# A change to a kernel

A Trainium2 kernel in Tile. Each change is traced through the code before it is run; then its result is given, and at the end why.

## The inputs

From the reference program:

~~~python
D_MODEL = 1024
BATCH = 1
SEQ = 512
DEPTH = 2
N_HEADS = 16
HEAD_DIM = D_MODEL // N_HEADS
D_FF = -(-8 * D_MODEL // (3 * 256)) * 256
N_A_LAYERS = DEPTH // 2
N_B_LAYERS = DEPTH - N_A_LAYERS
BLOCK = 128
ROPE_THETA = 10000.0
NORM_EPS = 1e-6
DILATED_BRANCHES = ((128, 1), (512, 4), (2048, 16))
DEPTH_2 = 1
HG_HEADS = 4
HG_KDIM = 128
HG_VDIM = 128
HG_KWIDTH = HG_HEADS * HG_KDIM
HG_WIDTH = HG_HEADS * HG_VDIM
DA_HEADS = 4
DA_HEAD_DIM = 64
DA_WIDTH = DA_HEADS * 2 * DA_HEAD_DIM
MIX_WIDTH = HG_WIDTH + DA_WIDTH
IN_SIZES = (HG_KWIDTH, HG_KWIDTH, HG_WIDTH, HG_WIDTH, DA_WIDTH, DA_WIDTH, DA_WIDTH)
IN_WIDTH = sum(IN_SIZES)
D_FF_2 = -(-8 * D_MODEL // (3 * 256)) * 256
CHUNK = 64
Q_BLOCK = 128
EPS = 1e-6
N_MOD = 6
_drawn_inputs = setup_inputs
def setup_inputs(seed=0):
    out = dict(first_inputs(seed))
    for name, value in second_inputs(seed + 1).items():
        if name != "x":
            out[name + "_2"] = value
    return out
def setup_inputs(seed=0):
    import zlib
    import numpy as np
    out = dict(_drawn_inputs(seed))
    spreads = {}
    factors = {'norm_mix': 3.272,
     'norm_kv': 8.0,
     'norm_ffn': 2.922,
     'norm_final': 2.708,
     'b_ada_2': 4.443,
     'norm1_w_2': 7.539,
     'hgrn_gnorm_w_2': 8.0,
     'diff_lambda_k1_2': 4.634,
     'diff_lambda_q2_2': 64.0,
     'diff_lambda_k2_2': 64.0,
     'diff_subln_w_2': 64.0,
     'norm2_w_2': 8.0,
     'final_norm_w_2': 7.678}
    for name, (base, spread) in spreads.items():
        noise = np.random.default_rng([zlib.crc32(name.encode()), seed]).standard_normal(out[name].shape)
        drawn = base * np.exp(spread * noise) if base else spread * noise
        out[name] = __import__('jax').numpy.asarray(drawn.astype(out[name].dtype))
    for name, factor in factors.items():
        out[name] = (out[name] * factor).astype(out[name].dtype)
    return out
~~~

## The kernel

This version passes the check below. Parts that the changes do not touch are left out, as marked.

~~~python
import math
from contextlib import ExitStack
import numpy as np
import concourse.bass as bass
import concourse.tile as tile
from concourse import mybir
from concourse._compat import with_exitstack
FT = mybir.dt.float32
FR = mybir.dt.float32r
U8 = mybir.dt.uint8
I32 = mybir.dt.int32
AF = mybir.ActivationFunctionType
OP = mybir.AluOpType
P = 128
T = 512
D = 1024
KT = 8
NTB = 4
FF = 2816
NF = FF // P
HALF = NF // 2
EPS = 1e-6
NEG = -(2.0 ** 100)
UNIT = 16
LATE = 2
ORDER_IN = (("f", 0), ("a", 0), ("va", 0), ("vh", 0), ("f", 1), ("a", 1), ("a", 2), ("f", 2), ("a", 3), ("f", 3),
            ("g", 0), ("g", 1), ("g", 2), ("g", 3))
ORDER2 = (4, 5, 0, 1, 6, 2, 7, 3)
LAT = 0.2
DMALAT = 1.6
RAWBUFS = 2
QKBUFS = 2
VZBUFS = 2
AHEAD = -0.1
POOLK = 2
SLACK = 5.0
SLACKD = 1.0
FORCE = 3
WARM = 9
VEC = {}
# ... lines 41 to 46 left out
NVEC = _o
CST = {"tri": 0, "nones": 1, "mask0": 2, "ident": 3}
def weight_plan():
    tiles = []
    gains = {}
    def gain(name, width, i0):
        for hu in range(i0 // 8, len(tiles) // 8):
            gains[hu] = (name, width)
    def form_a(name, m_list, nk=KT, k0=0, c0=0):
        for m in m_list:
            for k in range(nk):
                tiles.append((name, (k0 + k) * P, c0 + m * P))
    def pair_k(name, ca, cb):
        wide_k((name, ca), (name, cb))
    def wide_k(*cols):
        for k in range(KT):
            for name, c in cols:
                tiles.append((name, k * P, c))
    def out_proj(name, order):
        for ks in (order[:KT - LATE], order[KT - LATE:]):
            for m in range(KT):
                for k in ks:
                    tiles.append((name, k * P, m * P))
    def ffn(g, u, d, wide=False):
        for half in range(2):
            for f in range(half * HALF, (half + 1) * HALF):
                if wide and f == 0:
                    wide_k((g, 0), (u, 0), (g, P))
                    continue
                if not wide or f != 1:
                    form_a(g, [f])
                form_a(u, [f])
            form_a(d, range(8), nk=HALF, k0=half * HALF)
# ... lines 80 to 117 left out
PLAN, GAINS = weight_plan()
NTILES = len(PLAN)
NUNITS = -(-NTILES // UNIT)
LNEXP = "natural_log_exp_and_others"
SILU = "silu_and_others"
SIGMOID = "sigmoid_and_others"
TABLES = {AF.Exp: LNEXP, AF.Ln: LNEXP, AF.Silu: SILU, AF.Sigmoid: SIGMOID}
class Pool:
    def __init__(self, core, pool):
        self.core, self.pool, self.rings = core, pool, {}
    def tile(self, shape, dtype, name, bufs=1, tag=None):
        t = self.pool.tile(shape, dtype, name=name, tag=tag or name, bufs=bufs)
        ring = self.rings.setdefault(tag or name, [])
        ring.append(t.tensor.name)
        if len(ring) > bufs:
            self.core.inherit(t.tensor.name, ring[-1 - bufs])
        return t
class Core:
    def __init__(self, nc):
        self.nc = nc
        self.pe_t = 0.0
# ... lines 139 to 148 left out
    def _span(self, ap):
        w = ap.ap[0][0]
        lo = ap.offset % w
        hi = lo + 1 + sum(s * (n - 1) for s, n in tuple(ap.ap)[1:])
        name = ap.tensor.name
        if ap.space == bass.MemoryType.PSUM:
            lo, hi = lo // 512 * 512, -(-hi // 512) * 512
        return name, lo, hi
    def inherit(self, name, old):
        t = [max(w, r) for _, _, w, r, _, _ in self.spans.pop(old, [])]
        if t:
            self.spans[name] = [(0, 1 << 30, 0.0, max(t), None, None)]
# ... lines 161 to 173 left out
    def _done(self, eng, outs, ins, t):
        for aps, write in ((ins, False), (outs, True)):
            for ap in aps:
                name, lo, hi = self._span(ap)
                kept = [e for e in self.spans.get(name, ()) if not (lo <= e[0] and e[1] <= hi and (write or e[4] is None
                                                                     and e[3] < t))]
                if not write:
                    kept = [e for e in kept if not (e[0] == lo and e[1] == hi and e[4] is None and e[5] == eng)]
                kept.append((lo, hi, t, 0.0, eng, None) if write else (lo, hi, 0.0, t, None, eng))
                self.spans[name] = kept
    def _run(self, eng, cost, outs, ins):
        t = max(getattr(self, eng), self._ready(eng, outs, ins)) + cost
        setattr(self, eng, t)
        self._done(eng, outs, ins, t + LAT)
        return t + LAT
    def mm(self, out, lhsT, rhs, start, stop, n=512, group=True):
        self.nc.tensor.matmul(out, lhsT, rhs, start=start, stop=stop, skip_group_check=not group)
        n = max(n, 16)
        cost = max(n / 600.0, 0.213) if rhs.dtype == FT else max(n / 2400.0, 0.105)
        return self._run("pe_t", cost + 0.003, [out], [lhsT, rhs])
    def tr(self, out, in_, ident):
        self.nc.tensor.transpose(out, in_, ident)
        return self._run("pe_t", 0.108, [out], [in_])
    def act(self, out, in_, func, n=512, **kw):
        need = TABLES.get(func)
        if need and need != self.table:
            self.preload(need)
        self.nc.scalar.activation(out, in_, func, **kw)
        aps = [kw[k] for k in ("scale", "bias") if k in kw and not isinstance(kw[k], float)]
        outs = [out] + ([kw["accum_out"]] if "accum_out" in kw else [])
        src = 0.05 if in_.space == bass.MemoryType.PSUM else 0.095
        return self._run("act_t", n / 1200.0 + src + (0.09 if aps else 0.0) + 0.09 * (len(outs) - 1), outs, [in_] + aps)
    def preload(self, name):
        if self.table == name:
            return
        self.table = name
        if name != SIGMOID:
            self.nc.scalar.preload_act_table_set(name)
        self.act_t = max(self.act_t, self.pe_t) + 1.28
    def _dve(self, n, rate, outs, ins):
        return self._run("dve_t", n / rate + 0.065 if n > 16 else 0.2, outs, ins)
    def tt(self, out, a, b, op, n=512):
        self.nc.vector.tensor_tensor(out, a, b, op)
        return self._dve(n, 960.0, [out], [a, b])
    def ptt(self, out, a, b, op, n=512):
        self.nc.gpsimd.tensor_tensor(out, a, b, op)
        return self._run("pool_t", n / 480.0 + 0.1, [out], [a, b])
    def ts(self, out, a, s1, s2, op0, op1=None, n=512, fast=True):
        if op1 is None:
            self.nc.vector.tensor_scalar(out, a, s1, None, op0)
        else:
            self.nc.vector.tensor_scalar(out, a, s1, s2, op0, op1)
        aps = [x for x in (s1, s2) if x is not None and not isinstance(x, (int, float))]
        return self._dve(n + (125 if aps and n > 16 else 0), 1920.0 if fast else 960.0, [out], [a] + aps)
    def stt(self, out, a, s, b, op0, op1, n=512):
        self.nc.vector.scalar_tensor_tensor(out, a, s, b, op0, op1)
        return self._dve(n + (0 if isinstance(s, float) else 58), 960.0, [out],
                         [a, b] + ([] if isinstance(s, float) else [s]))
    def ttr(self, out, a, b, s, first, op0, op1, acc, n=512):
        self.nc.vector.tensor_tensor_reduce(out, a, b, s, first, op0, op1, acc)
        return self._dve(n, 960.0, [out, acc], [a, b])
    def where(self, out, mask, a, n=512):
        self.nc.vector.copy_predicated(out, mask, a)
        return self._dve(n, 960.0, [out], [a, mask, out])
    def recip(self, out, a):
        self.nc.vector.reciprocal(out, a)
        return self._dve(16, 960.0, [out], [a])
    def copy(self, out, a, n=512):
        self.nc.vector.tensor_copy(out, a)
        return self._dve(n, 960.0, [out], [a])
    def dma(self, out, a, kb, sbuf=False):
        self.nc.sync.dma_start(out, a)
        t = max(self.dma_t, self._ready("dma_t", [out], [a] if sbuf else []) + 1.4, self.pe_t + 1.4) + kb / 360.0
        self.dma_t = t
        self._done("dma_t", [out], [a] if sbuf else [], t + DMALAT)
        return t + DMALAT
    def now(self):
        return self.pe_t + LAT
    def there(self, *aps):
        t = self._ready("pe_t", (), aps)
        if t > self.pe_t:
            yield t
    def clear(self, *aps):
        t = self._ready("pe_t", aps, ())
        while t > self.pe_t:
            yield t
            t = self._ready("pe_t", aps, ())
    def set(self, flag, t=0.0):
        self.flags[flag] = t
    def get(self, *flags):
        for f in flags:
            if f not in self.flags:
                yield f
        t = max(self.flags[f] for f in flags)
        if t > self.pe_t:
            yield t
    def alloc(self, n=1):
        if len(self.free) < n:
            yield lambda: len(self.free) >= n
        got, self.free = self.free[:n], self.free[n:]
        t = max((max(e[2], e[3]) for b in got for e in self.spans.get(self.psum, ()) if e[0] <= b * 512 < e[1]),
                default=0.0)
        if t > self.pe_t:
            yield t
        return got
    def reserve(self, banks):
        self.held = [b for b in banks if b not in self.free]
        self.free = [b for b in self.free if b not in banks]
    def release(self, banks):
        self.free += [b for b in banks if b not in self.held]
        self.held = [b for b in self.held if b not in banks]
    def spawn(self, gen, prio=10):
        th = [prio, len(self.threads), gen, None, 0.0]
        self.threads.append(th)
# ... lines 288 to 314 left out
def kernel_body(ctx: ExitStack, tc, wst, wada, xT, vec, cst, rope, bias1, alibi, hmask, out):
    nc = tc.nc
    E = Core(nc)
    ctx.enter_context(tc.manual_schedule())
    persist = ctx.enter_context(tc.tile_pool(name="persist", bufs=1))
    wpool = Pool(E, ctx.enter_context(tc.tile_pool(name="wpool", bufs=1)))
    tmp = Pool(E, ctx.enter_context(tc.tile_pool(name="tmp", bufs=1)))
    psum = ctx.enter_context(tc.tile_pool(name="psum", bufs=1, space=bass.MemoryType.PSUM))
    ps = psum.tile([P, 8, 512], FT, name="ps")
    E.psum = ps.tensor.name
    h = persist.tile([P, KT, T], FT, name="h")
    persist.tile([P, 40], FT, name="gap0")
    xh = persist.tile([P, KT, T], FR, name="xh")
    xl = persist.tile([P, KT, T], FR, name="xl")
    vt = persist.tile([P, NVEC], FT, name="vt")
    cr = persist.tile([P, 4, P], FR, name="cr")
    ones = persist.tile([P, 1], FT, name="ones")
    epst = persist.tile([P, 1], FT, name="eps")
    mod = persist.tile([P, 48], FT, name="mod")
    sc = persist.tile([P, KT], FT, name="sc")
    acc = persist.tile([P, T], FT, name="acc")
    acc2 = persist.tile([P, T], FT, name="acc2")
    rb = persist.tile([P, T], FT, name="rb")
    rc = persist.tile([P, 4, NTB], FT, name="rc")
    gv = persist.tile([P, 64], FT, name="gv")
    persist.tile([P, 88], FT, name="gap1")
    def V(name, k=0, n=1):
        o, _ = VEC[name]
        return vt[:, o + k:o + k + n]
    ident = cr[:, CST["ident"], :].bitcast(FT)
    def C(name):
        return cr[:, CST[name], :]
    raw, half_hi, half_lo, highs, lows = {}, {}, {}, {}, {}
    state = {"loaded": 0, "prepped": 0, "i": 0}
    NHALF = -(-NTILES // 8)
    def load_unit():
        u = state["loaded"]
        t = wpool.tile([P, UNIT * P], FT, name="wraw", bufs=RAWBUFS)
        n = min(UNIT, NTILES - u * UNIT) * P
        E.dma(t[:, 0:n], wst[u, :, 0:n], n / 2)
        raw[u] = t
        state["loaded"] += 1
    quiet, by_hand = [], {0, 1, 2, 3}
    def raise_(hu):
        out, a, w, v, op, args = highs[hu].pop(0)
        d = E.act(out, a, AF.Copy, n=w) if v is None else E.act(out, a, AF.Copy, scale=v, n=w)
        lows[hu].append((d, op, args, w))
    def lower(hu):
        _, op, args, w = lows[hu].pop(0)
        op(*args, n=w)
# ... lines 365 to 379 left out
    def flush(hu):
        if hu in by_hand:
            return
        while highs.get(hu):
            raise_(hu)
        while lows.get(hu):
            lower(hu)
    def load_ahead():
        while state["loaded"] < NUNITS:
            old = 2 * (state["loaded"] - RAWBUFS)
            if any(x >= state["prepped"] or highs[x] or lows[x] for x in range(max(old, 0), old + 2)):
                break
            load_unit()
    def prep_half(split=1):
# ... lines 394 to 397 left out
        src = raw[u][:, b * 1024:b * 1024 + n]
        hi = wpool.tile([P, 1024], FR, name="whi", bufs=3)
        lo = wpool.tile([P, 1024], FR, name="wlo", bufs=3)
# ... lines 401 to 431 left out
    def take(n):
        i = state["i"]
        state["i"] += n
        return i
    def skip_to_unit():
        state["i"] = -(-state["i"] // UNIT) * UNIT
    HALVES = (slice(0, T // 2), slice(T // 2, T))
    FULL = slice(0, T)
    def xs(k):
        return xh[:, k, :], xl[:, k, :]
    def mm3(o, w, x, first, last, n=T):
        E.mm(o, w[0], x[0], first, False, n=n)
        E.mm(o, w[0], x[1], False, False, n=n)
        E.mm(o, w[1], x[0], False, last, n=n)
    def frees(flag):
        return lambda k: E.set(f"{flag}{k}", E.now())
    def gemm_a(bank, i0, x=xs, nk=KT, stride=1, look=2, top=NHALF - 1, cols=FULL, hook=None, need=None, ks=None):
        n = cols.stop - cols.start
        ks = ks or range(nk)
# ... lines 451 to 460 left out
    def gemm_wide(banks, i0, hook=None, need=None, wide=False, halves=None):
        ny = len(banks)
        for t, cols in enumerate(halves or (FULL,)):
            top = (i0 + ny * KT - 1) // 8 if halves and not t else NHALF - 1
            for k in range(KT):
# ... lines 466 to 476 left out
                yield
    def split_hi(k, gain=None):
        if gain is None:
            return E.act(xh[:, k, :], h[:, k, :], AF.Copy)
        return E.act(xh[:, k, :], h[:, k, :], AF.Copy, scale=V(gain, k))
    def split_lo(k, gain=None):
        if gain is None:
            return E.tt(xl[:, k, :], h[:, k, :], xh[:, k, :].bitcast(FT), OP.subtract)
        return E.stt(xl[:, k, :], h[:, k, :], V(gain, k), xh[:, k, :].bitcast(FT), OP.mult, OP.subtract)
    def square(a, k, gain=None, c=FULL):
        n = c.stop - c.start
        if k == 0 and a is not None:
            q = a[:, c]
        elif n == T:
            q = tmp.tile([P, T], FT, name="sq", bufs=2)
        else:
            q = tmp.tile([P, n], FT, name="sqh", bufs=4)
        if gain is None:
            return q, E.act(q, h[:, k, c], AF.Square, n=n)
        return q, E.act(q, h[:, k, c], AF.Square, scale=V(gain, k), n=n)
    SPLIT = {"L2": KT - 2, "Z": KT - 2}
    tail = {}
    def update(m, bank, tag, x=True, gain=None, scale=None, gain2=None, after=None, t=None):
        c = FULL if t is None else HALVES[t]
        n = c.stop - c.start
# ... lines 502 to 509 left out
        if x and after is None:
            d1 = split_hi(m, gain)
            yield d1
            d1 = split_lo(m, gain)
            E.set(f"{tag}x{m}", d1)
        if tag == "F2":
# ... lines 516 to 519 left out
            if m < KT - 2:
# ... lines 521 to 524 left out
                yield from E.get(f"F2e{i - 1}")
                yield E.tt(q, q, tail["F2q", t], OP.add, n=n)
                E.set(f"F2c{i - 1}")
            if m > 1:
# ... lines 529 to 535 left out
        if last and t:
            yield from E.get(f"{tag}s")
        q, d = square(acc, m, c=c)
        if gain2:
            q2, d2 = square(acc2, m, gain2, c)
# ... lines 541 to 545 left out
        if m:
            d = E.tt(acc[:, c], acc[:, c], q, OP.add, n=n)
        if gain2:
            yield d2
            if m:
                d = E.tt(acc2[:, c], acc2[:, c], q2, OP.add, n=n)
        E.set(f"{tag}a{m}" + ("" if t is None else f"_{t}"), d)
        if x and after is not None:
            yield from E.get(f"{after}{m}")
            d1 = split_hi(m, gain)
            yield d1
            d1 = split_lo(m, gain)
            E.set(f"{tag}x{m}", d1)
    ALL = tuple(range(NTB))
    BLOCKS = ((0, 1), (2, 3))
    def col_sums(src, bank, tbs=ALL, c0=0, first=True, s0=0):
        for tb in tbs:
            E.mm(ps[:, bank, c0 + tb:c0 + tb + 1], src[:, tb * P - s0:(tb + 1) * P - s0], ones, first, True, n=16,
                 group=False)
            first = False
    def newton(dst, y, m, n):
        t = tmp.tile([P, 2, n], FT, name="nw", bufs=4)
        E.stt(t[:, 0], y, -0.5, m, OP.mult, OP.mult, n=4)
        E.tt(t[:, 1], t[:, 0], y, OP.mult, n=4)
        return E.stt(dst, t[:, 1], 1.5, y, OP.add, OP.mult, n=4)
    def rsqrt_cols(dst, m, n=NTB):
        t = tmp.tile([P, 2, n], FT, name="rs", bufs=4)
        yield E.act(t[:, 0], m, AF.Ln, n=4)
        yield E.act(t[:, 1], t[:, 0], AF.Exp, scale=-0.5, n=4)
        yield newton(dst, t[:, 1], m, n)
    def rstd_bank(dst, bank, width, tbs=ALL):
        n = len(tbs)
        src = ps[:, bank, tbs[0]:tbs[0] + n]
        m = tmp.tile([P, n], FT, name="ms", bufs=4)
        t = tmp.tile([P, 2, n], FT, name="rs", bufs=4)
        d = E.act(t[:, 0], src, AF.Ln, scale=1.0 / width, bias=epst, n=4)
        E.ts(m, src, 1.0 / width, EPS, OP.mult, OP.add, n=4)
        yield d
        yield E.act(t[:, 1], t[:, 0], AF.Exp, scale=-0.5, n=4)
        yield newton(dst, t[:, 1], m, n)
    def rstd_cols(dst, src, bank, width, tbs=ALL):
        col_sums(src, bank, tbs)
        yield E.now()
        yield from rstd_bank(dst, bank, width, tbs)
    def bcast(src, bank, tbs=ALL):
        for i, tb in enumerate(tbs):
            E.tr(ps[:, bank, tb * P:(tb + 1) * P], src[:, i:i + 1].to_broadcast([P, P]), ident)
    def norm(tag, cols, banks=None, table=None, gate=None):
        yield from E.get(f"{tag}a{KT - 1}")
        if gate:
            yield from E.get(gate)
        b = banks or (yield from E.alloc())
        preload()
        yield from rstd_cols(rc[:, 0], acc, b[0], D)
        if table:
            preload(table)
        E.set(cols, E.pe_t)
        bcast(rc[:, 0], b[0])
        yield E.now()
        E.set(f"{tag}rb", E.act(rb, ps[:, b[0], :], AF.Copy))
        if banks is None:
            E.release(b)
    def preload(name=LNEXP):
        E.preload(name)
    KEYS = (((1, 0), (3, 384)), ((2, 0),), ((0, 0),))
    QRYS = (((2, 0), (0, 384)), ((1, 0),), ((3, 0),))
    GW = (512, 256, 512)
    KPOS = {j: (g, c0) for g, bl in enumerate(KEYS) for j, c0 in bl}
    ZB = ((0, 1), (2,), (3, 4))
    ROWS = (slice(0, 64), slice(64, 128))
    def zv(g, hd, c0, c1):
        if g == 1:
            return ps[:, 2, hd * 256 + c0:hd * 256 + c1]
        return ps[:, ZB[g][hd], c0:c1]
    def zview(g):
        if g == 1:
            return ps[:, 2, :].rearrange("p (hd n) -> p hd n", hd=2)
        return ps[:, ZB[g][0]:ZB[g][0] + 2, :]
    def make_pad(pool):
        t = pool.tile([P, 2, P], FR, name="pad")
        nc.gpsimd.memset(t.bitcast(FT), 0.0)
        return t
    def fill_pad(pad, rows):
        for hd in range(2):
            E.act(pad[ROWS[hd], hd, :], rows(hd), AF.Copy, n=P)
    PASSES = ((0, 0), (0, 1), (1, 0))
    def split_two(t, lo, src, scale):
        for hd in range(2):
            r = ROWS[hd]
            E.act(t[r, hd, :], src[r, :], AF.Copy, scale=scale)
        for hd in range(2):
            r = ROWS[hd]
            a, b = src[r, :], t[r, hd, :].bitcast(FT)
            yield E._ready("dve_t", (), (b,)) - AHEAD
            E.stt(lo(hd), a, scale, b, OP.mult, OP.subtract)
    def stacked(pool, name, src, bufs=1, scale=1.0):
        t = pool.tile([P, 2, T], FR, name=name + "st", bufs=bufs)
        yield from split_two(t, lambda hd: t[ROWS[1 - hd], hd, :], src, scale)
        return t
    def doubled(pool, name, src, bufs=1, scale=1.0):
        t = pool.tile([P, 2, T], FR, name=name + "hh", bufs=bufs)
        lo = pool.tile([P, T], FR, name=name + "lo", bufs=bufs)
        yield from split_two(t, lambda hd: lo[ROWS[hd], :], src, scale)
        return t, lo
    def double(t):
        for hd in range(2):
            d = E.dma(t[ROWS[1 - hd], hd, :].bitcast(FT), t[ROWS[hd], hd, :].bitcast(FT), 128, sbuf=True)
        return d
    def place(t, src, other):
        for hd in range(2):
            d = E.dma(t[ROWS[hd ^ other], hd, :].bitcast(FT), src[ROWS[hd], :], 128, sbuf=True)
        return d
    def stacked_by_dma(pool, name, src, hi, bufs):
        t = pool.tile([P, 2, T], FR, name=name + "st", bufs=bufs)
        yield E.act(hi.bitcast(FR), src, AF.Copy)
        place(t, hi, 0)
        yield E.tt(src.bitcast(FR), src, hi, OP.subtract)
        return t, place(t, src, 1)
    def doubled_by_dma(pool, name, src, hi, bufs):
        t = pool.tile([P, 2, T], FR, name=name + "hh", bufs=bufs)
        lo = pool.tile([P, T], FR, name=name + "lo", bufs=bufs)
        yield E.act(hi.bitcast(FR), src, AF.Copy)
        place(t, hi, 0)
        d = place(t, hi, 1)
        E.tt(lo, src, hi, OP.subtract)
        return (t, lo), d
    def out_operand(tag, o, flags, xfree, order=tuple(range(KT))):
        def add_k(k):
            yield from E.get(*flags[k], f"{xfree}{k}")
            yield E.act(xh[:, k, :], o[:, k, :], AF.Copy)
            E.set(f"{tag}k{k}", E.tt(xl[:, k, :], o[:, k, :], xh[:, k, :].bitcast(FT), OP.subtract))
        for k in order:
            E.spawn(add_k(k), 5)
    def out_proj(tag, upd, order=tuple(range(KT)), scale=None, halves=None):
        def partial(m, b):
            yield E.now()
            if scale is None:
                E.tt(h[:, m, :], ps[:, b, :], h[:, m, :], OP.add)
            else:
                E.stt(h[:, m, :], ps[:, b, :], scale(m), h[:, m, :], OP.mult, OP.add)
            E.release([b])
        early, late = order[:KT - LATE], order[KT - LATE:]
# ... lines 688 to 702 left out
        for t, cols in enumerate(halves or (FULL,)):
# ... lines 704 to 719 left out
    def ffn(tag, pool, explicit, upd, split=False):
        ph = [pool.tile([P, T], FR, name=f"ph{i}") for i in range(HALF)]
        pl = [pool.tile([P, T], FR, name=f"pl{i}") for i in range(HALF)]
        def act_chain(half, f, bg, bu):
            if half:
                yield from E.get(f"{tag}d{f}")
            s = pool.tile([P, T], FT, name="fs", bufs=2)
# ... lines 727 to 729 left out
            else:
                yield from E.get(f"{tag}rb")
                g = pool.tile([P, T], FT, name="fg", bufs=2)
                u = pool.tile([P, T], FT, name="fu", bufs=2)
# ... lines 734 to 774 left out
    for u in range(2):
        raw[u] = wpool.tile([P, UNIT * P], FT, name="wraw", bufs=RAWBUFS)
# ... lines 777 to 793 left out
    def evac_v(tag, pool, p, bank, vz, keep=False):
        yield from E.get(f"{tag}0rb")
        f = pool.tile([P, T], FT, name="vT", bufs=2)
# ... lines 797 to 807 left out
        t = vz[p] = pool.tile([P, NTB, 4, 64], FR, name="vz", bufs=VZBUFS)
        z = ps[:, b[0], :].rearrange("p (j hd e) -> p j hd e", j=NTB, hd=2)
        hi = t[:, :, 0:4:3, :]
# ... lines 811 to 815 left out
        def evac(bank):
            yield E.now()
            r, x = slice(hd * 64, hd * 64 + 64), slice(64 - hd * 64, 128 - hd * 64)
            yield E.act(o[r, p, :], ps[x, bank, :], AF.Copy)
            d = E.tt(o[r, p, :], ps[r, bank, :], o[r, p, :], OP.add)
            E.release([bank])
            E.set(f"{tag}o{p}_{hd}", d)
# ... lines 823 to 834 left out
    def attention0(pool):
        o = pool.tile([P, KT, T], FT, name="o")
        vz, pad = {}, make_pad(pool)
        qk = {}
        def evac_qk(p, which, bank, scale, keep=False):
            yield from E.get("A0rb", *([f"Af{which}{p - 1}"] if p else []))
            f = pool.tile([P, T], FT, name="qkf", bufs=2)
            d = E.stt(f, ps[:, bank, :], scale, rb, OP.mult, OP.mult)
            E.release([] if keep else [bank])
            if keep:
# ... lines 845 to 850 left out
            hi = pool.tile([P, T], FT, name="hin")
# ... lines 852 to 860 left out
        def first_hook(k):
            if k == 2:
                prep_half(split=2)
            for kk in range(3) if k == 0 else range(k + 2, min(k + 3, KT)):
# ... lines 865 to 871 left out
                for ks in (kk - 1, kk)[0:1 + (kk == KT - 1)] if kk else ():
                    q, d = square(acc, ks)
                    if ks:
                        d = E.tt(acc, acc, q, OP.add)
                    E.set(f"A0a{ks}", d)
            if k == KT - 3:
                by_hand.clear()
                E.act(cr, constants, AF.Copy)
        def pair(p):
# ... lines 881 to 883 left out
            def chain(g):
                n = 2 * GW[g]
                if p:
                    yield from E.get(f"Ae{g}_{p - 1}")
                t = e[g] = pool.tile([P, 2, GW[g]], FT, name=f"e{g}")
                yield E.ts(t.bitcast(I32), z[g].bitcast(I32), 0x7FFFFFFF, None, OP.bitwise_and, n=n, fast=False)
                yield E.act(t, t, AF.Exp, scale=-1.0, n=n)
                yield E.act(t, t, AF.Ln, bias=1.0, n=n)
                yield E.stt(t, z[g], 0.0, t, OP.max, OP.add, n=n)
                if p:
                    yield from E.get(f"Asp{g}_{p - 1}")
                hi = pool.tile([P, 2, GW[g]], FR, name=f"sph{g}")
                lo = pool.tile([P, 2, GW[g]], FR, name=f"spl{g}")
                sp[g] = (hi, lo)
                yield E.act(hi, t, AF.Copy, n=n)
                E.set(f"As{g}_{p}", E.tt(lo, t, hi.bitcast(FT), OP.subtract, n=n))
            def weights(g):
                n = 2 * GW[g]
                yield E.now()
                d = E.act(e[g], z[g], AF.Exp, n=n)
                E.set(f"Az{g}_{p}", d)
                if last:
                    E.release(ZB[g])
                yield d
                if p:
                    yield from E.get(f"Apv{p - 1}_0", f"Apv{p - 1}_1")
                hi = pool.tile([P, 2, GW[g]], FR, name=("wh0", "wh1", "sph2")[g])
                lo = pool.tile([P, 2, GW[g]], FR, name=("wl0", "wl1", "spl2")[g])
                w[g] = (hi, lo)
                yield E.act(hi, e[g], AF.Copy, n=n)
                d = E.tt(lo, e[g], hi.bitcast(FT), OP.subtract, n=n)
                E.set(f"Ae{g}_{p}")
                E.set(f"Aw{g}_{p}", d)
            def merge():
                t = e[1][:, :, P:]
                yield E.tt(t, t, e[0][:, :, GW[0] - P:], OP.add, n=2 * P)
                hi, lo = (x[:, :, P:] for x in sp[1])
                yield E.act(hi, t, AF.Copy, n=2 * P)
                yield E.tt(lo, t, hi.bitcast(FT), OP.subtract, n=2 * P)
            def suffix(j):
                g, c0 = KPOS[j]
                for hd in range(2 - (g == 1)):
                    for j2 in range(3 if j > 1 else 2, j - 1, -1):
                        g2, c2 = KPOS[j2]
                        n = T - P * j2
                        for i in range(2):
                            st = C("tri") if j2 == j else C("nones")
                            if g == 1:
                                E.mm(z[1][:, :, P * (j2 - j):], st, sp[g2][i][:, :, c2:c2 + n], False, True, n=2 * n,
                                     group=False)
                            else:
                                E.mm(zv(g, hd, c0 + P * (j2 - j), c0 + T - P * j), st, sp[g2][i][:, hd, c2:c2 + n],
                                     False, True, n=n, group=False)
            yield from E.get(f"Aq{p}", f"Ak{p}")
            (qh, ql), kk = qk["q", p], qk["k", p]
            for g, blocks in enumerate(KEYS):
                yield from E.get(f"Az{g}_{p - 1}")
                for low in range(2):
                    for j, c0 in blocks:
                        for hd in range(2):
# ... lines 944 to 949 left out
                            first = not low and c0 == 0 and not (g == 1 and hd)
                            E.mm(zv(g, hd, c0, c0 + T - P * j), st, mv, first, False, n=T - P * j, group=False)
                mask = cr[:, CST["mask0"]:CST["mask0"] + 1, :]
                if g == 1:
                    E.mm(z[1][:, :, 0:P], C("ident"), mask.to_broadcast([P, 2, P]), False, True, n=2 * P, group=False)
                for hd in range(2 * (g != 1)):
                    nb = len(blocks)
                    out4 = zv(g, hd, 0, T).rearrange("p (a b) -> p a b", b=P)
                    E.mm(out4[:, 0:3 * nb - 2:3, :], C("ident"), mask.to_broadcast([P, nb, P]), False, True,
                         n=nb * P, group=False)
                E.spawn(chain(g), 10)
# ... lines 961 to 966 left out
            E.spawn(weights(1), 10)
            yield E._ready("pe_t", (), [sp[1][1]])
            suffix(1)
            E.spawn(weights(0), 10)
# ... lines 971 to 1011 left out
    def ada(pool):
        tiles = []
        def load():
            i = len(tiles)
            if i < 6 * KT:
                wt = pool.tile([P, D], FT, name="adaw", bufs=4)
                E.dma(wt, wada[i // KT, i % KT], 512)
                tiles.append(wt)
# ... lines 1020 to 1024 left out
        for j in range(6):
            a = pool.tile([P, D], FT, name="adacc")
# ... lines 1027 to 1034 left out
            hi = pool.tile([P, D], FR, name="adah")
            yield E.act(hi, a, AF.Copy, n=D)
            lo = pool.tile([P, D], FR, name="adal")
# ... lines 1038 to 1043 left out
            row = pool.tile([1, D], FT, name="adar", bufs=2)
# ... lines 1045 to 1047 left out
            r8 = pool.tile([KT, P], FT, name="ada8", bufs=2)
# ... lines 1049 to 1055 left out
    X0 = (0, 4, 6)
    def softmax_rows(s, g, z, bias, mx, den, flag, heads=(0, 1)):
        nh = len(heads)
        d, x0 = 0.0, X0[g] * nh // 2
# ... lines 1060 to 1080 left out
    def attention1(pool):
        o = pool.tile([P, KT, T], FT, name="o")
        vz, pad = {}, make_pad(pool)
        bias = pool.tile([P, T], FT, name="bias")
        rp = pool.tile([P, 2, T], FT, name="rp")
# ... lines 1086 to 1088 left out
        def evac_qk(p, which, bank, scale, x):
# ... lines 1090 to 1092 left out
            f = pool.tile([P, T], FT, name="rf", bufs=2)
            fs = pool.tile([P, T], FT, name="rfs", bufs=2)
            t1 = pool.tile([P, T], FT, name="rt", bufs=2)
# ... lines 1096 to 1115 left out
        def rope_scale():
            yield from E.get("B0rb")
            for i in range(2):
                d = E.tt(rp[:, i, :], rp[:, i, :], rb, OP.mult)
            E.set("Brope", d)
        def head(p, hd):
            r = slice(hd * 64, hd * 64 + 64)
            md = pool.tile([P, 2, 4], FT, name=f"md{hd}", bufs=2)
            mx, den = md[:, 0, :], md[:, 1, :]
            s, w = [None] * 3, [None] * 3
            def rows(g):
                s[g] = pool.tile([P, 1, GW[g]], FT, name=f"s{g}{hd}")
# ... lines 1128 to 1139 left out
            def weights(g):
# ... lines 1141 to 1145 left out
                hi = pool.tile([P, 1, n], FR, name=f"wh{g}{hd}")
                lo = pool.tile([P, 1, n], FR, name=f"wl{g}{hd}")
# ... lines 1148 to 1187 left out
        def pair(p):
            for hd in range(2):
                E.spawn(head(p, hd), 10 + 2 * p + hd)
# ... lines 1191 to 1222 left out
    def explicit_x(bank, gain, shift, tag, t):
# ... lines 1224 to 1226 left out
        def start(k):
            u = us[k] = tmp.tile([P, n], FT, name="ut", bufs=3)
            if k % 3 == POOLK:
                return E.tt(u, ps[:, bank, c], h[:, k, c], OP.mult, n=n)
            return E.stt(u, ps[:, bank, c], gain(k), h[:, k, c], OP.mult, OP.mult, n=n)
# ... lines 1232 to 1248 left out
    def mod_col(j):
        return lambda k: mod[:, j * 8 + k:j * 8 + k + 1]
    ga, gb = gv[:, 0:8], gv[:, 8:16]
    def modulation():
        yield from E.get("mod")
        for g, j, names in ((ga, 8, ("norm1", "norm_final")), (gb, 32, ("norm2",))):
            E.ts(g, mod[:, j:j + 8], 1.0, None, OP.add, n=8)
            for n in names:
                d = E.tt(g, g, V(n, 0, 8), OP.mult, n=8)
        E.set("mods", d)
    def norm_in(t):
# ... lines 1260 to 1263 left out
        b = yield from E.alloc(2)
        col_sums(acc, b[0], tbs)
        col_sums(acc2, b[0], tbs, NTB, False)
        yield from E.get(f"L2q_{t}")
        for x in range(2):
            col_sums(tail["L2", t][x], b[0], tbs, NTB * x, False, t * T // 2)
        E.set("L2s")
        yield E.now()
        m = tmp.tile([P, 2, 2], FT, name="mi", bufs=4)
        e = tmp.tile([P, 2], FT, name="me", bufs=4)
        E.ts(m[:, 0, :], ps[:, b[0], r], 1.0 / D, EPS, OP.mult, OP.add, n=4)
        E.ts(e, m[:, 0, :], EPS, None, OP.mult, n=4)
        yield E.stt(m[:, 1, :], ps[:, b[0], NTB + tbs[0]:NTB + tbs[0] + 2], 1.0 / D, e, OP.mult, OP.add, n=4)
        rr = tmp.tile([P, 2, 2], FT, name="ri", bufs=4)
        yield from rsqrt_cols(rr.rearrange("p a b -> p (a b)"), m.rearrange("p a b -> p (a b)"))
        bcast(rr[:, 1, :], b[1], tbs)
        E.tt(rc[:, 0, r], rr[:, 0, :], rr[:, 0, :], OP.max, n=4)
        yield E.now()
        yield from explicit_x(b[1], lambda k: ga[:, k:k + 1], mod_col(0), "L2", t)
        E.release(b)
        E.set(f"L2n{t}")
    def residual_in():
        yield from E.get("L2n0", "L2n1")
        b = yield from E.alloc()
        bcast(rc[:, 0], b[0])
        yield E.now()
        yield E.act(rb, ps[:, b[0], :], AF.Copy)
        E.release(b)
        for k in range(KT):
            E.stt(h[:, k, :], h[:, k, :], V("norm_final", k), rb, OP.mult, OP.mult)
            yield E.dve_t + 1.0
        E.set("L2h", E.dve_t)
    def norm_half(tag, t, bank):
# ... lines 1297 to 1310 left out
        else:
            col_sums(acc, b[0], tbs)
            yield from E.get(f"{tag}q_{t}")
            col_sums(tail[tag, t][0], b[0], tbs, 0, False, t * T // 2)
            E.set(f"{tag}s")
        yield E.now()
        r = tmp.tile([P, 2], FT, name="rh", bufs=4)
        quiet.append(t)
        yield from rstd_bank(r, b[0], D, tbs)
        quiet.pop()
        bcast(r, b[1], tbs)
        yield E.now()
    def norm_mid(tag, t, gain, shift):
        b = []
        yield from norm_half(tag, t, b)
        yield from explicit_x(b[1], gain, shift, tag, t)
        if t:
            preload(SILU)
        E.release(b)
    def head_norm(pool, bank, width, gain, dst):
        yield E.now()
        q = pool.tile([P, T], FT, name="hsq", bufs=2)
        E.act(q, ps[:, bank, :], AF.Square)
        yield E.act(dst, ps[:, bank, :], AF.Copy)
        c = tmp.tile([P, NTB], FT, name="hc", bufs=4)
        yield from rstd_cols(c, q, bank, width)
        bcast(c, bank)
        yield E.now()
        yield E.stt(dst, dst, gain, ps[:, bank, :], OP.mult, OP.mult)
    def layer2(pool):
        o = pool.tile([P, KT, T], FT, name="o")
        vh = pool.tile([P, NTB, 512], FT, name="vh")
        va = pool.tile([P, NTB, 512], FT, name="va")
        hm = pool.tile([P, 7, P], U8, name="hm")
        hmf = pool.tile([P, 7, P], FT, name="hmf", tag="at", bufs=2)
        E.dma(hmf, hmask, 448)
        fq, qk = {}, {}
        lb, om, nlam, sub = gv[:, 16:20], gv[:, 20:24], gv[:, 24:25], gv[:, 25:26]
        def setup():
            yield from E.get("L2n1")
            E.copy(hm, hmf, n=7 * P)
            t = gv[:, 32:48]
            l0, l1 = V("lb", 0, 4), V("lb", 4, 4)
            E.tt(t[:, 0:4], l0, l1, OP.max, n=4)
            E.tt(t[:, 4:8], l0, t[:, 0:4], OP.subtract, n=4)
            E.tt(t[:, 8:12], l1, t[:, 0:4], OP.subtract, n=4)
            lp = pool.tile([P, T], FT, name="lp", tag="hsq", bufs=2)[:, 0:P].rearrange("p (a b) -> p a b", a=2)
            for i in range(2):
                d = E.ttr(lp[:, i, :], V("lam", 128 * i, 64), V("lam", 128 * i + 64, 64), 1.0, 0.0, OP.mult, OP.add,
                          t[:, 12 + i:13 + i], n=64)
            yield d
            yield E.act(t[:, 4:14], t[:, 4:14], AF.Exp, n=10)
            E.tt(t[:, 0:4], t[:, 4:8], t[:, 8:12], OP.add, n=4)
            E.recip(t[:, 0:4], t[:, 0:4])
            E.tt(lb, t[:, 4:8], t[:, 0:4], OP.mult, n=4)
            E.ts(om, lb, -1.0, 1.0, OP.mult, OP.add, n=4)
            E.tt(nlam, t[:, 13:14], t[:, 12:13], OP.subtract, n=1)
            E.ts(nlam, nlam, -0.2, None, OP.add, n=1)
            E.set("Csetup", E.ts(sub, V("subln"), 0.8, None, OP.mult, n=1))
        def evac_f(hd, bank):
            yield from E.get("Csetup")
            if hd >= 2:
                yield from E.get(f"Chgo{hd - 2}")
            f = pool.tile([P, T], FT, name="hf", bufs=2)
            k = pool.tile([P, T], FT, name="hk", bufs=2)
            fq[hd] = [f, k]
            yield E.act(f, ps[:, bank, :], AF.Sigmoid)
            E.release([bank])
            yield E.ts(f, f, om[:, hd:hd + 1], lb[:, hd:hd + 1], OP.mult, OP.add)
            E.set(f"Cf{hd}", E.ts(k, f, -1.0, 1.0, OP.mult, OP.add))
        def evac_q(hd, bank):
            if hd >= 2:
                yield from E.get(f"Chgo{hd - 2}")
            q = pool.tile([P, T], FT, name="hq", bufs=2)
            fq["q", hd] = q
            E.set(f"Chq{hd}", E.act(q, ps[:, bank, :], AF.Copy))
            E.release([bank])
        def evac_a(hd, which, bank):
            if hd >= 1:
                yield from E.get(f"Cqk{hd - 1}")
            if which == "q":
                qk["q", hd] = yield from stacked(pool, "q", ps[:, bank, :], scale=0.125)
                d = E.dve_t + LAT
            else:
                qk["k", hd] = yield from doubled(pool, "k", ps[:, bank, :])
                d = double(qk["k", hd][0])
            E.release([bank])
            E.set(f"C{which}{hd}", d)
        def evac_g(hd, bank):
            yield from E.get(f"Chgo{hd}")
            sg = pool.tile([P, T], FT, name="sg", tag="hf", bufs=2)
            yield E.act(sg, ps[:, bank, :], AF.Silu)
            E.release([bank])
            E.set(f"Co{hd}", E.tt(o[:, hd, :], o[:, hd, :], sg, OP.mult))
        def vcols(dst, flag):
            b = yield from E.alloc(NTB)
            i = take(4 * KT)
            for k in range(KT):
                w = wtile(i + 4 * k, 4)
                for tb in range(NTB):
                    c = slice(tb * P, (tb + 1) * P)
                    y = ps[:, b[tb], :]
                    E.mm(y, xh[:, k, c], w[0], k == 0, False)
                    E.mm(y, xh[:, k, c], w[1], False, False)
                    E.mm(y, xl[:, k, c], w[0], False, k == KT - 1)
                    yield
            def evac():
                yield E.now()
                for tb in range(NTB):
                    d = E.act(dst[:, tb, :], ps[:, b[tb], :], AF.Copy)
                    E.release([b[tb]])
                    yield d
                E.set(flag, d)
            E.spawn(evac(), 4)
        def one(evac, *args, **kw):
            b = yield from E.alloc()
            yield from gemm_a(b[0], take(KT), **kw)
            E.spawn(evac(*args, b[0]), 4)
        def hgrn(heads):
            for hd in heads:
# ... lines 1431 to 1433 left out
                at = pool.tile([P, 10, P], FT, name="at", bufs=2)
                a4 = at[:, 0:4, :]
                def blocks(b):
                    for t4 in range(4):
                        c = slice(t4 * P, (t4 + 1) * P)
                        E.mm(ps[:, b, c], k[:, c], q[:, c], True, True, n=P)
# ... lines 1440 to 1492 left out
        AB = (0, 2, 0)
        TB = (0, 2, 1)
        biases = []
        def load_bias(hd):
            biases.append(pool.tile([P, T], FT, name="al", bufs=2))
            E.dma(biases[-1], alibi[hd], 256)
        def attn():
            yield lambda: not E.held
            load_bias(0)
            for hd in range(4):
# ... lines 1503 to 1506 left out
                avh = pool.tile([P, NTB, P], FR, name="avh")
                avl = pool.tile([P, NTB, P], FR, name="avl")
# ... lines 1509 to 1513 left out
                mx = pool.tile([P, 8], FT, name="mx")
                den = pool.tile([P, 8], FT, name="den")
                s, w = [None] * 3, [None] * 3
                def rows(g):
                    s[g] = pool.tile([P, 2, GW[g]], FT, name=f"s{g}")
# ... lines 1519 to 1532 left out
                def weights(g):
                    n = GW[g]
                    yield E.now()
                    z = ps[:, TB[g], 0:n]
                    hi = pool.tile([P, n], FR, name=f"wh{g}")
                    lo = pool.tile([P, n], FR, name=f"wl{g}")
                    w[g] = (hi, lo)
                    yield E.act(hi, z, AF.Copy, n=n)
                    E.set(f"Cw{g}_{hd}", E.tt(lo, z, hi.bitcast(FT), OP.subtract, n=n))
# ... lines 1542 to 1603 left out
    def scaled(t):
        c = HALVES[t]
        for k in range(KT):
            if k < KT - 1:
                yield from E.get(f"Za{k}" + (f"_{t}" if k > SPLIT["Z"] - 1 else ""))
            else:
                yield from E.get(f"Zq_{t}")
            yield E.act_t - SLACK
            d = E.act(h[:, k, c], h[:, k, c], AF.Copy, scale=V("final", k), n=T // 2)
            E.set(f"Zs{k}_{t}", d)
    def final(t):
        c = HALVES[t]
        b = []
        E.spawn(scaled(t), 3)
        yield from norm_half("Z", t, b)
        for k in range(KT):
            yield from E.get(f"Zs{k}_{t}")
            d = E.tt(h[:, k, c], ps[:, b[1], c], h[:, k, c], OP.mult, n=T // 2)
            if k % 2:
                E.dma(out[:, k - 1:k + 1, c], h[:, k - 1:k + 1, c], 256, sbuf=True)
            yield d
    def down(nxt, **kw):
        def upd(m, b, half, t=None):
            return update(m, b, nxt if half else None, scale=kw.get("scale"), x=kw.get("x", True),
                          gain2=kw.get("gain2"), t=t)
        return upd
    def main():
        with tc.tile_pool(name="attn0", bufs=1) as pool:
            pool = Pool(E, pool)
            yield from attention0(pool)
        with tc.tile_pool(name="ffn0", bufs=1) as pool:
# ... lines 1635 to 1641 left out
        with tc.tile_pool(name="attn1", bufs=1) as pool:
            pool = Pool(E, pool)
            yield from attention1(pool)
        with tc.tile_pool(name="ffn1", bufs=1) as pool:
# ... lines 1646 to 1651 left out
        with tc.tile_pool(name="layer2", bufs=1) as pool:
# ... lines 1653 to 1656 left out
        with tc.tile_pool(name="ffn2", bufs=1) as pool:
# ... lines 1658 to 1662 left out
def _cols(a):
    return np.ascontiguousarray(a.reshape(-1, P).T)
# ... lines 1665 to 1678 left out
    mult = (dist <= 128).astype(int) + (dist % 4 == 0) + (dist % 16 == 0)
# ... lines 1680 to 1689 left out
def pack(inputs):
    a = {k: np.asarray(v) for k, v in inputs.items()}
    w = {"w_qkv_a": a["w_qkv_a"][0], "w_o_a": a["w_o_a"][0], "w_kv": a["w_kv"], "w_q_b": a["w_q_b"][0],
         "w_o_b": a["w_o_b"][0], "w_in_2": a["w_in_2"][0], "w_out_2": a["w_out_2"][0],
         "w_ffn_gate_2": a["w_ffn_gate_2"][0], "w_ffn_up_2": a["w_ffn_up_2"][0], "w_ffn_down_2": a["w_ffn_down_2"][0]}
    for i in range(2):
        w[f"w_gate{i}"], w[f"w_up{i}"], w[f"w_down{i}"] = a["w_gate"][i], a["w_up"][i], a["w_down"][i]
    wst = np.zeros((NUNITS, P, UNIT * P), np.float32)
    for t, e in enumerate(PLAN):
        if e is not None:
            n, r, c = e
            u, j = divmod(t, UNIT)
            wst[u, :, j * P:(j + 1) * P] = w[n][r:r + P, c:c + P]
    wada = np.ascontiguousarray(a["w_ada_2"][0].reshape(KT, P, 6, D).transpose(2, 0, 1, 3))
    xT = np.ascontiguousarray(a["x"][0].T.reshape(KT, P, T).transpose(1, 0, 2))
    lam = [a[f"diff_lambda_{n}_2"][0] for n in ("q1", "k1", "q2", "k2")]
    parts = {"norm_mix0": _cols(a["norm_mix"][0]), "norm_mix1": _cols(a["norm_mix"][1]), "norm_kv": _cols(a["norm_kv"]),
             "norm_ffn0": _cols(a["norm_ffn"][0]), "norm_ffn1": _cols(a["norm_ffn"][1]),
             "norm_final": _cols(a["norm_final"]), "norm1": _cols(a["norm1_w_2"][0]), "norm2": _cols(a["norm2_w_2"][0]),
             "final": _cols(a["final_norm_w_2"]), "c": _cols(a["c_2"][0]), "b_ada": _cols(a["b_ada_2"][0]),
             "gnorm": _cols(a["hgrn_gnorm_w_2"][0]), "subln": _cols(a["diff_subln_w_2"][0]),
             "lb": np.concatenate([_cols(a["hgrn_lb_logits_2"][i]) for i in range(2)], axis=1),
             "lam": np.broadcast_to(np.concatenate(lam)[None, :], (P, 256))}
    vec = np.ascontiguousarray(np.concatenate([parts[n] for n in VEC], axis=1))
    return dict(wst=wst, wada=wada, xT=xT, vec=vec, **_constants())
_ORDER = ("wst", "wada", "xT", "vec", "cst", "rope", "bias1", "alibi", "hmask")
def kernel(**inputs):
    import concourse.bacc as bacc
    from concourse.bass_utils import run_bass_kernel_spmd
    arrays = pack(inputs)
    nc = bacc.Bacc("TRN2", target_bir_lowering=False, num_devices=1)
    args = [nc.dram_tensor(n, arrays[n].shape, mybir.dt.from_np(arrays[n].dtype), kind="ExternalInput").ap()
            for n in _ORDER]
    out = nc.dram_tensor("out", (P, KT, T), FT, kind="ExternalOutput").ap()
    with tile.TileContext(nc) as tc:
        kernel_body(tc, *args, out)
    r = run_bass_kernel_spmd(nc, [arrays], core_ids=[0])
    got = r.results[0]["out"]
    return np.ascontiguousarray(got.transpose(1, 0, 2).reshape(D, T).T[None])
~~~

## The check

Each version is built for the chip and then run in the instruction-level simulator with its race detector on. The run must end, and the outputs must be finite and agree with the reference within bounds. A version can fail by a data race, a semaphore race, a deadlock, NaN or inf, wrong values, a read of memory that it has not written, or a refusal by the build. The simulator fills memory that was never written with NaN and refuses most reads of bytes that still belong to an earlier tile. Tile gives a tile its slot at its first write; tiles of one tag take their slots in the order in which the code first writes them, while other ready work may be reordered; a deadlock over slots is found when the kernel is built.

## Change 1, to the kernel above

~~~diff
--- before.py
+++ after.py
@@ -916,7 +916,7 @@
                 E.set(f"Aw{g}_{p}", d)
             def merge():
                 t = e[1][:, :, P:]
-                yield E.tt(t, t, e[0][:, :, GW[0] - P:], OP.add, n=2 * P)
+                yield E.tt(t, t, e[0][:, :, GW[0] - P:], OP.subtract, n=2 * P)
                 hi, lo = (x[:, :, P:] for x in sp[1])
                 yield E.act(hi, t, AF.Copy, n=2 * P)
                 yield E.tt(lo, t, hi.bitcast(FT), OP.subtract, n=2 * P)
~~~

### Trace

1. There is one hunk, in `merge()` inside `attention0`. `OP.add` becomes `OP.subtract` in the tensor-tensor on `t = e[1][:, :, P:]` and `e[0][:, :, GW[0] - P:]`. The output, both inputs, `n=2 * P`, pool tags `e0`/`e1`, PSUM banks and dependencies keep their form. No semaphore is named.

2. Is the new operation legal? The operands are float32 SBUF views of shape [128, 2, 128]: columns 128:256 of a 256-wide tile and columns 384:512 of a 512-wide tile. `E.tt` already takes `OP.subtract` for every `lo` split. The output coincides exactly with the first input, as before. No refusal arises from this operand.

3. Could ordering or slots change? The instruction stays on VectorE with the same access patterns and the same modelled cost, `_dve(n, 960.0, ...)`. The cost does not depend on `op`, so the thread order that `Core` produces is unchanged. The next lines still write `hi, lo = (x[:, :, P:] for x in sp[1])`. Race, deadlock and stale-read suspicions close on this.

4. What do the two slices hold? `KEYS = (((1, 0), (3, 384)), ((2, 0),), ((0, 0),))`. Group 1 is key block 2 with query blocks 2 and 3, so columns 128:256 are key block 2 against query block 3. Group 0 columns 384:512 are key block 3 against query block 3. `chain(g)` leaves in `e[g]` max(z, 0) + ln(1 + exp(-|z|)), which is softplus of the score and never negative.

5. Who consumes the merged value? For j = 1, `range(3 if j > 1 else 2, j - 1, -1)` gives j2 = 2, 1. Block 3 is skipped, so its contribution reaches j = 1 only through the merged columns of `sp[1]`. For j2 = 2, n = 512 - 256 = 256 and `C("nones")` multiplies both merged query columns. For j = 0, j2 = 2, 1, 0 uses them again. For j = 2 and 3 the loop starts at 3 and reads block 3 directly. The call order around the merge is partly left out, but `suffix(1)` omits j2 = 3, which makes the merge necessary.

6. What does the sign do? By the constant's name and its use, `nones` subtracts column sums over 128 keys. With S2 and S3 the softplus sums for one query, the passing version adds -(S2 + S3) to the log weights of blocks 1 and 0. The change adds -(S2 - S3) = S3 - S2. For example, with S2 = 150 and S3 = 210, the term moves from -360 to +60. Query block 3 loses the bound that kept its weights at or below one.

7. Does the result stay finite? `weights(g)` runs `E.act(e[g], z[g], AF.Exp, n=n)` with no maximum removed. fp32 exp overflows a little above 88, and then `lo = e - hi` is inf minus inf, a NaN. A smaller excess also suffices: weights near exp(44) put about 1e19 into `o`, hence into `h`, and `square` overflows in the next norm, whose sum goes through Ln.

8. How large can S3 - S2 be? The drawn weights are not printed. `norm_mix` is scaled by 3.272, and q and k both pass that norm, so scores grow by about 10.7. Under a common 0.02 weight spread with a gain near one, q and k have spread about 2.1, and a 64-wide product scaled by 1/8 has spread about 4.4. Softplus spread is then near 2.6, a sum of 128 near 29, and the difference of two blocks near 41 for late queries. The diagonal mask makes S3 small for early queries, but 16 heads with dozens of late queries each give many draws beyond 44, and some beyond 88. With smaller weights the outcome would be finite but wrong.

9. Weighing: the wrong sign is certain on every schedule and reaches all heads. The printed gain makes positive exponents large enough for overflow likely, ahead of any finite comparison. The forecast is inf or NaN, with finite wrong values as the alternative if the undisplayed weights are small.

Verdict before the run: it produces NaN or inf (chance of passing: 2 in 100).

### Result

The version produced NaN or inf.

~~~text
NonfiniteError: dt.float32@ps_69_set:[[4096, 128], [1, 1024]]_acted has 119 nonfinite elements, 0.090789794921875%
~~~

## Why change 1 failed

Another version passed the same check. Against the failing version (the hunks that bear on the fault; 4 others are left out):

~~~diff
--- before.py
+++ after.py
@@ -916,7 +935,7 @@
                 E.set(f"Aw{g}_{p}", d)
             def merge():
                 t = e[1][:, :, P:]
-                yield E.tt(t, t, e[0][:, :, GW[0] - P:], OP.subtract, n=2 * P)
+                yield E.tt(t, t, e[0][:, :, GW[0] - P:], OP.add, n=2 * P)
                 hi, lo = (x[:, :, P:] for x in sp[1])
                 yield E.act(hi, t, AF.Copy, n=2 * P)
                 yield E.tt(lo, t, hi.bitcast(FT), OP.subtract, n=2 * P)
~~~

The fault is `E.tt(t, t, e[0][:, :, GW[0] - P:], OP.subtract, n=2 * P)`. `t` holds softplus values of key block 2 and the other operand those of key block 3, both for query block 3. `suffix(1)` and `suffix(0)` run j2 from 2 downwards, so block 3 reaches them only through this merge. The passing sum S2 + S3 becomes S2 - S3. The `nones` product then adds S3 - S2 to the log weights, and a positive exponent becomes possible.

`weights(g)` applies `E.act(e[g], z[g], AF.Exp, n=n)` with no maximum subtracted. Above about 88.7 fp32 exp is inf. The message fits: 119 of 128 x 1024 = 131072 elements is 0.0908 per cent. A width of 1024 is `2 * GW[g]` for g = 0 or 2, the groups holding key blocks 1 and 0. The activation is therefore likely this Exp; the message does not say which group.

The repair's line back to `OP.add` restores S2 + S3 and cures the cause. The repair's 4 other hunks are not printed, so nothing is claimed of them; this line alone sets the sign of the merge. The rule comes from the code's arithmetic. A chip run (not run) would be harmed too: ScalarE computes in fp32, and even a finite result would carry the wrong sign.

The trace in hindsight. Steps 5 to 7 decided it: block 3 enters through the merge alone, its sign flips, and the unshifted Exp overflows.

Step 2 is false in "every `lo` split": `split_two`, and `split_lo` with a gain, make the low part with `E.stt`. Other splits do use `E.tt` with `OP.subtract`, so its conclusion stands.

Step 5 is false in "both merged query columns": of the 256 columns only the 128 of query block 3 are merged; the other 128, query block 2, are untouched.

Step 7 is false in its side path, "weights near exp(44) put about 1e19" and "square overflows": exp(44) is about 1.29e19, whose square, 1.65e38, is below the fp32 limit of 3.4e38. The path through `o` and `h` also rests on values not printed.

Step 8 rests on a guessed weight spread of 0.02. The result settles its doubt: some exponents do exceed 88. The passing version has no second fault to carry.

To carry over. When a sign changes in a running sum that feeds an exponential, check which terms reach each consumer only through that sum, and whether the exponent keeps its upper bound where no maximum is subtracted.
